# A change to a kernel

A Trainium2 kernel in Tile. Each change is traced through the code before it is run; then its result is given, and at the end why.

## The inputs

From the reference program:

~~~python
D_MODEL = 1024
BATCH = 1
SEQ = 1024
DEPTH = 2
N_MIXERS = 2
N_META = 16
POOL_WINDOWS = (2, 4, 8, 16)
N_POOL_GROUPS = len(POOL_WINDOWS)
POOL_GC = D_MODEL // N_POOL_GROUPS
HEAD_DIM = 64
N_HEADS = D_MODEL // (2 * HEAD_DIM)
V_DIM = 2 * HEAD_DIM
Q_BLOCK = 128
N_BUCKETS = 32
MAX_DISTANCE = 128
D_FF = ((8 * D_MODEL + 3 * 256 - 1) // (3 * 256)) * 256
N_POOL_LAYERS = (DEPTH + 1) // 2
N_ATTN_LAYERS = DEPTH // 2
RMS_EPS = 1e-6
NEG_INF = -1e30
kernel_name = "hybrid_pool_diffattn_swiglu"
_drawn_inputs = setup_inputs
def setup_inputs(seed: int = 0) -> dict:
    key = jax.random.key(seed)
    ks = jax.random.split(key, 20)
    f32 = jnp.float32
    nrm = lambda k, s, sc: jax.random.normal(k, s, f32) * sc
    D, F = D_MODEL, D_FF
    return {
        "x": nrm(ks[0], (BATCH, SEQ, D), 1.0),
        "meta_tokens": nrm(ks[1], (N_META, D), 1.0),
        "rel_bias": nrm(ks[2], (N_BUCKETS, N_HEADS), 0.5),
        "mix_norm_g": 1.0 + nrm(ks[3], (DEPTH, D), 0.05),
        "ffn_norm_g": 1.0 + nrm(ks[4], (DEPTH, D), 0.05),
        "pool_w": nrm(ks[5], (N_POOL_LAYERS, N_POOL_GROUPS, POOL_GC, POOL_GC), POOL_GC ** -0.5),
        "pool_scale": 1.0 + nrm(ks[6], (N_POOL_LAYERS, D), 0.1),
        "attn_w_qkv": nrm(ks[7], (N_ATTN_LAYERS, D, 3 * D), D ** -0.5),
        "attn_w_o": nrm(ks[8], (N_ATTN_LAYERS, D, D), D ** -0.5),
        "lambda_q1": nrm(ks[9], (N_ATTN_LAYERS, HEAD_DIM), 0.1),
        "lambda_k1": nrm(ks[10], (N_ATTN_LAYERS, HEAD_DIM), 0.1),
        "lambda_q2": nrm(ks[11], (N_ATTN_LAYERS, HEAD_DIM), 0.1),
        "lambda_k2": nrm(ks[12], (N_ATTN_LAYERS, HEAD_DIM), 0.1),
        "subln_g": 1.0 + nrm(ks[13], (N_ATTN_LAYERS, V_DIM), 0.05),
        "ffn_w_gate": nrm(ks[14], (DEPTH, D, F), D ** -0.5),
        "ffn_w_up": nrm(ks[15], (DEPTH, D, F), D ** -0.5),
        "ffn_w_down": nrm(ks[16], (DEPTH, F, D), F ** -0.5),
        "final_norm_g": 1.0 + nrm(ks[17], (D,), 0.05),
    }
def setup_inputs(seed=0):
    import zlib
    import numpy as np
    out = dict(_drawn_inputs(seed))
    spreads = {}
    factors = {}
    for name, (base, spread) in spreads.items():
        noise = np.random.default_rng([zlib.crc32(name.encode()), seed]).standard_normal(out[name].shape)
        drawn = base * np.exp(spread * noise) if base else spread * noise
        out[name] = __import__('jax').numpy.asarray(drawn.astype(out[name].dtype))
    for name, factor in factors.items():
        out[name] = (out[name] * factor).astype(out[name].dtype)
    return out
~~~

## The kernel

This version passes the check below. Parts that the changes do not touch are left out, as marked.

~~~python
import math
from contextlib import ExitStack
import numpy as np
import concourse.bass as bass
import concourse.tile as tile
from concourse import mybir
F32 = mybir.dt.float32
F32R = mybir.dt.float32r
AF = mybir.ActivationFunctionType
ALU = mybir.AluOpType
AX = mybir.AxisListType
P = 128
D = 1024
KT = D // P
N_META = 16
SEQ = 1024
L = SEQ + N_META
F = 2816
FT = F // P
NH = 8
HD = 64
WC = (348, 348, 344)
C0 = (0, 348, 696)
NCH = 3
WMAX = 348
HALO = 16
KB = 116
NKB = 9
NBUCK = 32
MAXDIST = 128
EPS = 1e-6
NEG = -1e30
LAMBDA_INIT = 0.8 - 0.6 * math.exp(-0.3 * 1)
BW = 240
NU = BW + P - 1
# ... lines 36 to 41 stand in the diff
        nc = self.nc
        self.const = ctx.enter_context(tc.tile_pool(name="const", bufs=1))
        self.xnp = ctx.enter_context(tc.tile_pool(name="xnp", bufs=6))
        self.wp = ctx.enter_context(tc.tile_pool(name="wp", bufs=4))
        self.psA = ctx.enter_context(tc.tile_pool(name="psA", bufs=2, space=bass.MemoryType.PSUM))
        self.psB = ctx.enter_context(tc.tile_pool(name="psB", bufs=4, space=bass.MemoryType.PSUM))
        c = self.const
        self.ident = c.tile([P, P], F32, name="ident")
        self.ones = c.tile([P, P], F32, name="ones")
        self.vec = c.tile([P, 49], F32, name="vec")
        self.eps = c.tile([P, 1], F32, name="eps")
        self.flip = c.tile([P, P], F32, name="flip")
# ... lines 54 to 59 stand in the diff
    def psb(self, nm):
# ... lines 61 to 67 stand in the diff
        nc.sync.dma_start(raw, src)
# ... lines 69 to 75 stand in the diff
        wh, wl = w
        xh, xl = x
# ... lines 78 to 124 stand in the diff
    def open_ffn_pools(self, ctx):
        tc = self.tc
        self.hp = ctx.enter_context(tc.tile_pool(name="hp", bufs=1, reuse_waits="tile"))
        self.dp = ctx.enter_context(tc.tile_pool(name="dp", bufs=4, reuse_waits="tile"))
        self.fp = ctx.enter_context(tc.tile_pool(name="fp", bufs=7, reuse_waits="tile"))
        self.tp = ctx.enter_context(tc.tile_pool(name="tp", bufs=2, reuse_waits="tile"))
    def mix_gen(self, c, mx, pw, r):
        nc = self.nc
        w = WC[c]
        h = self.hs[c]
        hr = self.xnp.tile([P, KT, WMAX + HALO], F32, tag="xx", name=f"hr_{c}")
# ... lines 136 to 140 left out
        src = {}
        def window(g):
            win = 2 << g
            eng = nc.gpsimd if g == 3 else nc.vector
# ... lines 145 to 166 left out
        for g in range(4):
# ... lines 168 to 175 left out
            for kk in range(2):
                k = 2 * g + kk
                t = x[:, kk, HALO : HALO + w]
                ph = self.fp.tile([P, WMAX], F32R, tag="ah", name=f"ph_{c}_{k}")
                pl = self.fp.tile([P, WMAX], F32R, tag="al", name=f"pl_{c}_{k}")
                nc.scalar.copy(ph[:, :w], t)
                eng = nc.gpsimd if kk and g < 3 else nc.vector
                eng.tensor_tensor(pl[:, :w], t, ph[:, :w].bitcast(F32), op=ALU.subtract)
                pp.append((ph[:, :w], pl[:, :w]))
            yield
            wv = [t.rearrange("p (g k n) -> p g k n", g=2, k=2) for t in pw[g // 2]]
            for mm in range(2):
                m = 2 * g + mm
                ps = self.psb(f"pm_{c}_{m}")
                for kk in range(2):
                    ww = [t[:, g % 2, kk, mm * P : mm * P + P] for t in wv]
# ... lines 192 to 198 stand in the diff
        def phase_a(f, c, g, u):
            a, b = rng[c]
            w = b - a
            xh, xl = xn[c]
            ps = self.psa(f"gu_{l}_{f}_{c}")
            for s, wt in ((0, g), (1, u)):
                for k in range(KT):
                    ww = [t[:, k * P : k * P + P] for t in wt]
# ... lines 207 to 215 stand in the diff
            nc.scalar.copy(ah[:, :w], at[:, :w])
            nc.vector.tensor_tensor(al[:, :w], at[:, :w], ah[:, :w].bitcast(F32), op=ALU.subtract)
            acts[f, c] = (ah[:, :w], al[:, :w])
        def phase_b(j, fs, c):
            a, b = rng[c]
            w = b - a
            h = self.hs[c]
            for m in range(KT):
                ps = self.psb(f"y_{l}_{j}_{c}_{m}")
                for i, f in enumerate(fs):
                    ww = [t[:, m * P : m * P + P] for t in down[f]]
                    self.mm3(ps[:, :w], ww, acts[f, c], i == 0, i == len(fs) - 1)
                nc.vector.tensor_tensor(h[:, m, a:b], h[:, m, a:b], ps[:, :w], op=ALU.add)
                yield
        def load_gu(f, eng=None):
            return (
                self.load_w(ap["gate"][l * FT + f], self.wp, f"g{l}_{f}", "w", eng),
                self.load_w(ap["up"][l * FT + f], self.wp, f"u{l}_{f}", "w", eng),
# ... lines 234 to 279 stand in the diff
        self.vdram = tc.dram_tile((NH, NU + 1), F32, name="vdram")
        self.lam = c.tile([P, 1], F32, name="lam")
        self.subg = c.tile([P, 1], F32, name="subg")
        with tc.tile_pool(name="su", bufs=1) as su:
            rb = su.tile([NBUCK + 1, NH], F32, name="rb")
            oh = su.tile([NBUCK + 1, NU + 1], F32, name="oh")
# ... lines 286 to 288 left out
            ps = self.psb("ps_bias")
            nc.tensor.matmul(ps[:NH, : NU + 1], rb, oh, start=True, stop=True)
            vs = su.tile([NH, NU + 1], F32, name="vs")
            nc.vector.tensor_copy(vs, ps[:NH, : NU + 1])
# ... lines 293 to 296 left out
            pr = su.tile([P, 2, HD], F32, name="pr")
# ... lines 298 to 303 left out
            nc.vector.scalar_tensor_tensor(self.lam, ex[:, 0:1], LAMBDA_INIT, ex[:, 1:2], op0=ALU.add, op1=ALU.subtract)
            nc.vector.tensor_scalar(self.subg, self.gcol("subg", 0), 1.0 - LAMBDA_INIT, None, op0=ALU.mult)
    def load_bias(self, h):
        raw = self.ap_pool.tile([P, BW], F32, tag="vt", bufs=2, name=f"braw_{h}")
        base = self.vdram[h : h + 1, :BW]
        src = bass.AP(tensor=base.tensor, offset=base.offset, ap=[[1, P], [1, BW]])
        self.nc.sync.dma_start(raw, src)
        ps = self.psb(f"bflip_{h}")
        self.nc.tensor.matmul(ps[:, :BW], self.flip, raw, start=True, stop=True)
        t = self.ap_pool.tile([P, BW], F32, tag="bias", name=f"bias_{h}")
        self.nc.scalar.copy(t, ps[:, :BW])
# ... lines 315 to 331 stand in the diff
        wt = s["w"][wi]
        if c == 1 and wi < 2:
            self.proj_w(h, s, wi + 1)
        a = N_META if (wi == 0 and c == 0) else 0
        b = WC[c]
        xh, xl = xn[c]
        ps = self.psb(f"pj_{h}_{wi}_{c}")
# ... lines 339 to 372 stand in the diff
        w = nk // nseg
        if nseg == 1:
            t = self.psa(f"s_{h}_{i}")
# ... lines 376 to 391 stand in the diff
        ssum = self.sp.tile([P, 2], F32, tag="ssum", name=f"ssum_{h}_{i}")
        E = []
        rs = self.sp.tile([P, 2], F32, tag="rs", name=f"rs_{h}_{i}")
        E = [None, None]
        for m in (1, 0):
            tail = main[m][:, nseg - 1, w - bw : w]
            nc.vector.tensor_tensor(tail, tail, bias, op=ALU.add)
            nm = negm[:, m : m + 1]
            nc.vector.tensor_reduce(nm, main[m], op=ALU.max, axis=AX.XY, negate=True)
            if k0:
                nm2 = self.sp.tile([P, 2], F32, tag="nm2", name=f"nm2_{h}_{m}")
# ... lines 403 to 409 stand in the diff
            if k0:
                s2 = self.sp.tile([P, 1], F32, tag="s2", name=f"s2_{h}_{m}")
                nc.scalar.activation(e[:, :k0], ovf[m], AF.Exp, bias=nm, accum_out=s2)
                nc.vector.tensor_tensor(sm, sm, s2, op=ALU.add)
            nc.vector.reciprocal(rs[:, m : m + 1], sm)
            if m:
                nc.vector.tensor_tensor(rs[:, 1:2], rs[:, 1:2], self.lam, op=ALU.mult)
                nc.gpsimd.tensor_scalar(e[:, :n], e[:, :n], rs[:, 1:2], 1.0, op0=ALU.mult, op1=ALU.mult)
            E[m] = e
        nc.vector.scalar_tensor_tensor(E[0][:, :n], E[0][:, :n], rs[:, 0:1], E[1][:, :n], op0=ALU.mult, op1=ALU.subtract)
        nb = -(-n // KB)
        end = min(nb * KB, L)
        if end > n:
            nc.gpsimd.memset(E[0][:, n:end], 0.0)
        return E[0]
    def flip_a(self, h, i, a):
# ... lines 426 to 433 stand in the diff
            for j, (kb, rows) in enumerate(grp):
                nc.tensor.transpose(pt[:rows, j, :], a[:, kb * KB : kb * KB + rows], self.ident)
            rows = grp[0][1]
            assert all(r == rows for _, r in grp)
            hv = ah[:rows, b0 : b0 + len(grp), :]
            nc.scalar.copy(hv, pt[:rows, : len(grp), :])
            nc.vector.tensor_tensor(al[:rows, b0 : b0 + len(grp), :], pt[:rows, : len(grp), :], hv.bitcast(F32), op=ALU.subtract)
        return ah, al
    def attend(self, h, s, i, aa, o8, ssq):
        nc = self.nc
# ... lines 444 to 462 stand in the diff
        nc.scalar.activation(sq, o8[:, i, :], AF.Square, accum_out=ssq[:, i : i + 1])
    def finish_head(self, h, o8, ssq):
        nc = self.nc
        st = self.sp.tile([P, 8], F32, tag="ost", name=f"ost_{h}")
        nc.scalar.activation(st, ssq, AF.Sqrt, bias=self.eps, scale=1.0 / (2 * HD))
        r8 = self.sp.tile([P, 8], F32, tag="r8", name=f"r8_{h}")
        nc.vector.reciprocal(r8, st)
        nc.gpsimd.tensor_tensor(o8, o8, r8.unsqueeze(2).to_broadcast([P, 8, P]), op=ALU.mult)
        return o8
    def store_head(self, h, o8, ox, rng):
        nc = self.nc
        if ox is None:
            oh = self.ap_pool.tile([P, SEQ], F32R, tag="oh", bufs=1, name=f"oh_{h}")
            ol = self.ap_pool.tile([P, SEQ], F32R, tag="ol", bufs=1, name=f"ol_{h}")
        for j in range(2):
            pt = self.psb(f"ot_{h}_{j}")
            for t in range(4):
                nc.tensor.transpose(pt[:, t * P : t * P + P], o8[:, 4 * j + t, :], self.ident)
            lo, hi = 512 * j, 512 * j + 512
            if ox is None:
                pieces = [(lo, hi, oh[:, lo:hi], ol[:, lo:hi])]
            else:
                pieces = []
                for c in range(NCH):
                    a, b = rng[c]
                    o = C0[c] + a - N_META
                    p0, p1 = max(lo, o), min(hi, o + b - a)
                    if p0 < p1:
                        pieces.append((p0, p1, *[t[:, NH - 1, a + p0 - o : a + p1 - o] for t in ox[c]]))
            for p0, p1, hv, lv in pieces:
                src = pt[:, p0 - lo : p1 - lo]
                nc.scalar.activation(hv, src, AF.Copy, scale=self.subg)
                nc.vector.scalar_tensor_tensor(lv, src, self.subg, hv.bitcast(F32), op0=ALU.mult, op1=ALU.subtract)
        if ox is None:
            nc.sync.dma_start(self.odram[h, 0], oh.bitcast(F32))
            nc.sync.dma_start(self.odram[h, 1], ol.bitcast(F32))
    def load_ox(self, c, rng):
        nc = self.nc
        a, b = rng[c]
        o = C0[c] + a - N_META
        pair = []
        for hl in range(2):
            t = self.xnp.tile([P, KT, WMAX + HALO], F32R, tag="xx", name=f"ox_{c}_{hl}")
            for h0, h1 in ((0, 6), (6, 7)):
# ... lines 507 to 601 stand in the diff
        tail = [(N_META, WC[0]), (0, WC[1]), (0, WC[2])]
        self.hdram = hdram = tc.dram_tile((NCH, P, KT, WMAX), F32, name="hdram")
        with ExitStack() as fctx:
            self.open_ffn_pools(fctx)
            self.hs = self.new_h("0")
            def load_x(c):
                src = ap["x"][:, KT * C0[c] : KT * (C0[c] + WC[c])].rearrange("p (k n) -> p k n", k=KT)
                for k0 in (0, 4):
                    nc.sync.dma_start(self.hs[c][:, k0 : k0 + 4, : WC[c]], src[:, k0 : k0 + 4, :])
            self.cnt = self.const.tile([P, 4, HALO], F32, name="cnt")
# ... lines 612 to 662 stand in the diff
    large = max_exact + (np.log(nf / np.float32(max_exact)) / np.float32(math.log(MAXDIST / max_exact)) * np.float32(NBUCK - max_exact)).astype(np.int32)
    large = np.minimum(large, NBUCK - 1)
    return np.where(n < max_exact, n, large)
def constants():
    onehot = np.zeros((NBUCK + 1, NU + 1), np.float32)
    delta = (NU - 1 - np.arange(NU)) - (P - 1)
    for x, d in enumerate(delta):
# ... lines 670 to 687 left out
def kernel(**inputs):
# ... lines 689 to 694 left out
    xt = np.concatenate([v["meta_tokens"], v["x"][0]], axis=0).T.reshape(KT, P, L).transpose(1, 0, 2)
    xt = np.concatenate([xt[:, :, C0[c] : C0[c] + WC[c]].reshape(P, -1) for c in range(NCH)], axis=1)
# ... lines 697 to 727 left out
~~~

## The check

Each version is built for the chip and then run in the instruction-level simulator with its race detector on. The run must end, and the outputs must be finite and agree with the reference within bounds. A version can fail by a data race, a semaphore race, a deadlock, NaN or inf, wrong values, a read of memory that it has not written, or a refusal by the build. The simulator fills memory that was never written with NaN and refuses most reads of bytes that still belong to an earlier tile. Tile gives a tile its slot at its first write; tiles of one tag take their slots in the order in which the code first writes them, while other ready work may be reordered; a deadlock over slots is found when the kernel is built. The race detector takes semaphore waits and drains, with what follows from them, as order. Queue order serves between TensorE's matmuls and transposes, except in the row-tile case below; on another engine it does not order a compute instruction's write after an earlier compute instruction's read, whatever the distance. It also counts as data races, when nothing orders them, two engines on one PSUM bank and 32-partition quadrant, reads included; two matmuls from different row tiles of one tiling mode into one bank and quadrant; and two Pool instructions in which different Q7 cores both read or both write the same 16 partitions, the cores being counted from each operand's start partition. A wait on an engine's compute instruction covers its earlier compute instructions. Most reads of SBUF or PSUM bytes last written under another tensor's name are refused, padding included.

## Change 1, to the kernel above

~~~diff
--- before.py
+++ after.py
@@ -36,6 +36,18 @@
 VCOLS = {"mix0": 0, "ffn0": 8, "mix1": 16, "ffn1": 24, "fin": 32, "pscale": 40, "subg": 48}
 def kblocks(n):
     return [(b, min(KB, L - b * KB)) for b in range(-(-n // KB))]
+def drain(*gens):
+    gens = list(gens)
+    while gens:
+        for g in list(gens):
+            if next(g, gens) is gens:
+                gens.remove(g)
+def fill(gen, n):
+    for _ in range(n):
+        next(gen, None)
+def seq(*gens):
+    for g in gens:
+        yield from g
 class Trunk:
     def __init__(self, ctx, tc, ap):
         self.ctx, self.tc, self.nc, self.ap = ctx, tc, tc.nc, ap
@@ -54,6 +66,7 @@
         nc.vector.memset(self.ones, 1.0)
         nc.vector.memset(self.eps, EPS)
         self.hs = None
+        self.pre = {0: {"w": {}}}
     def gcol(self, nm, k):
         o = VCOLS[nm] + k
         return self.vec[:, o : o + 1]
@@ -61,7 +74,7 @@
         return self.psB.tile([P, 512], F32, tag="b", name=nm)
     def psa(self, nm):
         return self.psA.tile([P, 2, 512], F32, tag="a", name=nm)
-    def load_w(self, src, pool, nm, tag, eng=None):
+    def load_w(self, src, pool, nm, tag, eng=None, pieces=1):
         nc = self.nc
         eng = eng or nc.vector
         raw = self.wp.tile([P, D], F32, tag="raw", bufs=2, name=f"raw_{nm}")
@@ -69,7 +82,9 @@
         wh = pool.tile([P, D], F32R, tag=f"{tag}h", name=f"{nm}_h")
         wl = pool.tile([P, D], F32R, tag=f"{tag}l", name=f"{nm}_l")
         nc.scalar.copy(wh, raw)
-        eng.tensor_tensor(wl, raw, wh.bitcast(F32), op=ALU.subtract)
+        step = D // pieces
+        for o in range(0, D, step):
+            eng.tensor_tensor(wl[:, o : o + step], raw[:, o : o + step], wh[:, o : o + step].bitcast(F32), op=ALU.subtract)
         return wh, wl
     def mm3(self, out, w, x, first, last):
         nc = self.nc
@@ -78,47 +93,62 @@
         nc.tensor.matmul(out, wh, xh, start=first, stop=False)
         nc.tensor.matmul(out, wh, xl, start=False, stop=False)
         nc.tensor.matmul(out, wl, xh, start=False, stop=last)
-    def rstd(self, h, a, b, nm, npe=2):
+    def rstd_gen(self, out, h, a, b, nm, lag=9):
         nc = self.nc
         w = b - a
-        ps = self.psb(f"ms_{nm}")
-        acc = self.tp.tile([P, WMAX], F32, tag="acc", name=f"acc_{nm}")
-        nacc = KT - npe
+        acc = self.tp.tile([P, WMAX], F32, tag="acc", bufs=3, name=f"acc_{nm}")
         for k in range(KT):
             sq = self.tp.tile([P, WMAX], F32, tag="sq", bufs=3, name=f"sq_{nm}_{k}")
             nc.scalar.activation(sq[:, :w], h[:, k, a:b], AF.Square)
-            if k >= nacc:
-                nc.tensor.matmul(ps[:, :w], self.ones, sq[:, :w], start=k == 0, stop=k == KT - 1)
-            elif k == 0:
+            if k == 0:
                 prev = sq
             else:
                 x = prev if k == 1 else acc
-                nc.gpsimd.tensor_tensor(acc[:, :w], x[:, :w], sq[:, :w], op=ALU.add)
-                if k == nacc - 1:
-                    nc.tensor.matmul(ps[:, :w], self.ones, acc[:, :w], start=True, stop=npe == 0)
-        nc.scalar.activation(acc[:, :w], ps[:, :w], AF.Sqrt, bias=self.eps, scale=1.0 / D)
-        r = self.tp.tile([P, WMAX], F32, tag="rstd", bufs=3, name=f"rstd_{nm}")
-        nc.vector.reciprocal(r[:, :w], acc[:, :w])
-        return r
-    def norm_gen(self, out, h, c, a, b, g, nm, npe=2, npool=3):
+                eng = nc.gpsimd if lag else nc.vector
+                eng.tensor_tensor(acc[:, :w], x[:, :w], sq[:, :w], op=ALU.add)
+        for _ in range(lag):
+            yield
+        ps = self.psb(f"ms_{nm}")
+        blk = [(j, min(KB, w - j)) for j in range(0, w, KB)]
+        ncol = len(blk)
+        rows = min(n for _, n in blk)
+        st = self.tp.tile([P, 2, 4], F32, tag="st", bufs=2, name=f"st_{nm}")
+        for j, (o, n) in enumerate(blk):
+            nc.tensor.matmul(ps[:n, j : j + 1], acc[:, o : o + n], self.ones[:, 0:1], start=True, stop=True)
+        parts = [(0, ncol, KB)] if rows == KB else [(0, ncol - 1, KB), (ncol - 1, ncol, rows)]
+        for c0, c1, n in parts:
+            nc.scalar.activation(st[:n, 0, c0:c1], ps[:n, c0:c1], AF.Sqrt, bias=self.eps[:n], scale=1.0 / D)
+            nc.vector.reciprocal(st[:n, 1, c0:c1], st[:n, 0, c0:c1])
+        yield
+        pr = self.psb(f"mr_{nm}")
+        for j, (o, n) in enumerate(blk):
+            nc.tensor.matmul(pr[:, o : o + n], st[:n, 1, j : j + 1].to_broadcast([n, P]), self.ident[:n, :n], start=True, stop=True)
+        nc.scalar.copy(acc[:, :w], pr[:, :w])
+        out[nm] = acc
+    def rstd(self, h, a, b, nm, lag=0):
+        out = {}
+        drain(self.rstd_gen(out, h, a, b, nm, lag))
+        return out[nm]
+    def norm_gen(self, out, h, c, a, b, g, nm, lag=9, npool=3):
         nc = self.nc
         w = b - a
-        r = self.rstd(h, a, b, nm, npe)
+        o = {}
+        yield from self.rstd_gen(o, h, a, b, nm, lag)
+        r = o[nm]
         yield
         xh = self.xnp.tile([P, KT, WMAX + HALO], F32R, tag="xx", name=f"xh_{nm}")
         xl = self.xnp.tile([P, KT, WMAX + HALO], F32R, tag="xx", name=f"xl_{nm}")
         for k in range(KT):
-            t = self.tp.tile([P, WMAX], F32, tag="sq", bufs=3, name=f"xt_{nm}_{k}")
+            t = self.tp.tile([P, WMAX], F32, tag="xt", bufs=3, name=f"xt_{nm}_{k}")
             nc.vector.scalar_tensor_tensor(t[:, :w], h[:, k, a:b], self.gcol(g, k), r[:, :w], op0=ALU.mult, op1=ALU.mult)
             nc.scalar.copy(xh[:, k, a:b], t[:, :w])
             eng = nc.gpsimd if (k % 2 == 1 and k // 2 < npool) else nc.vector
             eng.tensor_tensor(xl[:, k, a:b], t[:, :w], xh[:, k, a:b].bitcast(F32), op=ALU.subtract)
             yield
         out[c] = (xh, xl)
-    def norm_split(self, h, c, a, b, g, nm, npe=2, npool=3):
+    def norm_split(self, h, c, a, b, g, nm, lag=9, npool=3):
         out = {}
-        for _ in self.norm_gen(out, h, c, a, b, g, nm, npe, npool):
-            pass
+        drain(self.norm_gen(out, h, c, a, b, g, nm, lag, npool))
         return out[c]
     def new_h(self, nm):
         return [self.hp.tile([P, KT, WMAX], F32, tag=f"h{c}", name=f"h{c}_{nm}") for c in range(NCH)]
@@ -192,7 +222,7 @@
                     self.mm3(ps[:, :w], ww, pp[kk], kk == 0, kk == 1)
                 nc.vector.scalar_tensor_tensor(h[:, m, :w], ps[:, :w], self.gcol("pscale", m), h[:, m, :w], op0=ALU.mult, op1=ALU.add)
             yield
-    def ffn(self, l, xn, rng, done, head=None, hook=None, nf=2):
+    def ffn(self, l, xn, rng, done, head=None, hook=None, tailhook=None, nf=2):
         nc, ap = self.nc, self.ap
         chunks = [list(range(i, min(i + nf, FT))) for i in range(0, FT, nf)]
         acts, down = {}, {}
@@ -207,9 +237,9 @@
                     self.mm3(ps[:, s, :w], ww, (xh[:, k, a:b], xl[:, k, a:b]), k == 0, k == KT - 1)
                     if k % 2:
                         yield
-            st = self.tp.tile([P, WMAX], F32, tag="silu", name=f"s_{l}_{f}_{c}")
+            st = self.tp.tile([P, WMAX], F32, tag="silu", bufs=3, name=f"s_{l}_{f}_{c}")
             nc.scalar.activation(st[:, :w], ps[:, 0, :w], AF.Silu)
-            at = self.tp.tile([P, WMAX], F32, tag="act", name=f"a_{l}_{f}_{c}")
+            at = st
             nc.vector.tensor_tensor(at[:, :w], ps[:, 1, :w], st[:, :w], op=ALU.mult)
             ah = self.fp.tile([P, WMAX], F32R, tag="ah", name=f"ah_{l}_{f}_{c}")
             al = self.fp.tile([P, WMAX], F32R, tag="al", name=f"al_{l}_{f}_{c}")
@@ -234,46 +264,37 @@
             )
         def load_d(f, eng=None):
             down[f] = self.load_w(ap["down"][l * FT + f], self.dp, f"d{l}_{f}", "d", eng)
-        def run(*gens):
-            gens = list(gens)
-            while gens:
-                for g in list(gens):
-                    if next(g, self) is self:
-                        gens.remove(g)
-        def seq(*gens):
-            for g in gens:
-                yield from g
         for j, fs in enumerate(chunks):
             first, last = j == 0, j == len(chunks) - 1
             if first or last:
-                eng = nc.gpsimd if first else None
+                eng = None
                 ws = {f: load_gu(f, eng) for f in fs}
                 for f in fs:
                     load_d(f, eng)
             if first:
                 for c in range(NCH):
                     main = seq(*[phase_a(f, c, *ws[f]) for f in fs], phase_b(j, fs, c))
-                    run(main, *([head(c + 1)] if head and c + 1 < NCH else []))
+                    drain(main, *([head(c + 1)] if head and c + 1 < NCH else []))
                 if hook:
                     hook()
             elif last:
-                for c in range(NCH):
-                    run(*[seq(*[phase_a(f, c, *ws[f]) for f in fs])])
-                    if c == 1:
-                        run(phase_b(j, fs, 0))
-                        done(0)
-                        run(phase_b(j, fs, 1))
-                        done(1)
-                run(phase_b(j, fs, NCH - 1))
-                done(NCH - 1)
+                aa = [seq(*[phase_a(f, c, *ws[f]) for f in fs]) for c in range(NCH)]
+                bb = [phase_b(j, fs, c) for c in range(NCH)]
+                drain(seq(aa[0], aa[1], bb[0]))
+                drain(bb[1], done(0))
+                drain(aa[2], done(1))
+                if tailhook:
+                    tailhook()
+                drain(bb[2])
+                drain(done(2))
             else:
                 for f in fs:
                     ws = load_gu(f)
                     load_d(f)
                     for c in range(NCH):
-                        run(phase_a(f, c, *ws))
+                        drain(phase_a(f, c, *ws))
                 for c in range(NCH):
-                    run(phase_b(j, fs, c))
+                    drain(phase_b(j, fs, c))
     def setup_bias(self):
         nc, ap, tc = self.nc, self.ap, self.tc
         c = self.const
@@ -315,17 +336,16 @@
         return t
     def attn_prep(self, h):
         s = self.pre.pop(h, {"w": {}})
-        s["bias"] = self.load_bias(h)
         pl = self.ap_pool
-        s["qh"] = pl.tile([P, L], F32R, tag="qh", name=f"qh_{h}")
-        s["ql"] = pl.tile([P, L], F32R, tag="ql", name=f"ql_{h}")
-        s["kh"] = pl.tile([P, L], F32R, tag="kh", name=f"kh_{h}")
+        for m in range(2):
+            s["qs", m] = pl.tile([P, SEQ], F32R, tag=f"qs{m}", name=f"qs{m}_{h}")
+            s["kd", m] = pl.tile([P, L], F32R, tag=f"kd{m}", name=f"kd{m}_{h}")
         s["kl"] = pl.tile([P, L], F32R, tag="kl", name=f"kl_{h}")
         s["vhl"] = pl.tile([KB, NKB, 2 * P], F32R, tag="vhl", name=f"vhl_{h}")
         return s
     def proj_w(self, h, s, wi):
         if wi not in s["w"]:
-            s["w"][wi] = self.load_w(self.ap["wqkv"][wi * NH + h], self.wp, f"w{wi}_{h}", "w")
+            s["w"][wi] = self.load_w(self.ap["wqkv"][wi * NH + h], self.wp, f"w{wi}_{h}", "w", self.nc.gpsimd if h else None, 4)
     def proj_step(self, h, s, xn, step):
         nc, ap = self.nc, self.ap
         wi, c = divmod(step, NCH)
@@ -339,34 +359,60 @@
         for k in range(KT):
             ww = [t[:, k * P : k * P + P] for t in wt]
             self.mm3(ps[:, : b - a], ww, (xh[:, k, a:b], xl[:, k, a:b]), k == 0, k == KT - 1)
+            if k % 2:
+                yield
         o, w = C0[c] + a, b - a
+        half = [slice(HD * m, HD * m + HD) for m in range(2)]
         if wi == 0:
-            qh, ql = s["qh"][:, o : o + w], s["ql"][:, o : o + w]
-            nc.scalar.activation(qh, ps[:, :w], AF.Copy, scale=HD ** -0.5)
-            nc.vector.scalar_tensor_tensor(ql, ps[:, :w], HD ** -0.5, qh.bitcast(F32), op0=ALU.mult, op1=ALU.subtract)
+            o -= N_META
+            sc = HD ** -0.5
+            for m in range(2):
+                own, oth = half[m], half[1 - m]
+                q = s["qs", m]
+                nc.scalar.activation(q[own, o : o + w], ps[own, :w], AF.Copy, scale=sc)
+                nc.vector.scalar_tensor_tensor(q[oth, o : o + w], ps[own, :w], sc, q[own, o : o + w].bitcast(F32), op0=ALU.mult, op1=ALU.subtract)
         elif wi == 1:
-            kh, kl = s["kh"][:, o : o + w], s["kl"][:, o : o + w]
-            nc.scalar.copy(kh, ps[:, :w])
-            nc.vector.tensor_tensor(kl, ps[:, :w], kh.bitcast(F32), op=ALU.subtract)
+            for m in range(2):
+                own, oth = half[m], half[1 - m]
+                k = s["kd", m]
+                nc.scalar.copy(k[own, o : o + w], ps[own, :w])
+                nc.vector.tensor_tensor(s["kl"][own, o : o + w], ps[own, :w], k[own, o : o + w].bitcast(F32), op=ALU.subtract)
+            if c == NCH - 1:
+                for m in range(2):
+                    own, oth = half[m], half[1 - m]
+                    k = s["kd", m].bitcast(F32)
+                    nc.sync.dma_start(k[oth, :], k[own, :])
         else:
             vt = self.ap_pool.tile([P, WMAX], F32, tag="vt", bufs=2, name=f"vt_{h}_{c}")
             nc.scalar.copy(vt[:, :w], ps[:, :w])
-            pt = self.psb(f"vtr_{h}_{c}").rearrange("p (b n) -> p b n", n=P)
-            bl = kblocks(L)[3 * c : 3 * c + 3]
-            for i, (kb, rows) in enumerate(bl):
-                nc.tensor.transpose(pt[:rows, i, :], vt[:, i * KB : i * KB + rows], self.ident)
-            full = 3 if c < 2 else 2
-            parts = [(0, full, KB)] + ([(2, 3, L - 8 * KB)] if c == 2 else [])
-            for i0, i1, rows in parts:
-                vh = s["vhl"][:rows, 3 * c + i0 : 3 * c + i1, 0:P]
-                vl = s["vhl"][:rows, 3 * c + i0 : 3 * c + i1, P : 2 * P]
-                nc.scalar.copy(vh, pt[:rows, i0:i1, :])
-                nc.vector.tensor_tensor(vl, pt[:rows, i0:i1, :], vh.bitcast(F32), op=ALU.subtract)
+            s["vt", c] = vt
+    def v_split(self, h, s, c):
+        nc = self.nc
+        vt = s.pop(("vt", c))
+        pt = self.psb(f"vtr_{h}_{c}").rearrange("p (b n) -> p b n", n=P)
+        for i, (kb, rows) in enumerate(kblocks(L)[3 * c : 3 * c + 3]):
+            nc.tensor.transpose(pt[:rows, i, :], vt[:, i * KB : i * KB + rows], self.ident)
+        full = 3 if c < 2 else 2
+        parts = [(0, full, KB)] + ([(2, 3, L - 8 * KB)] if c == 2 else [])
+        for i0, i1, rows in parts:
+            vh = s["vhl"][:rows, 3 * c + i0 : 3 * c + i1, 0:P]
+            vl = s["vhl"][:rows, 3 * c + i0 : 3 * c + i1, P : 2 * P]
+            nc.scalar.copy(vh, pt[:rows, i0:i1, :])
+            nc.vector.tensor_tensor(vl, pt[:rows, i0:i1, :], vh.bitcast(F32), op=ALU.subtract)
+    def proj_gen(self, h, s, xn, order):
+        for wi, c in order:
+            drain(self.proj_step(h, s, xn, wi * NCH + c))
+            yield
+        while True:
+            yield
+    def v_pending(self, h, s):
+        for c in range(NCH):
+            if ("vt", c) in s:
+                self.v_split(h, s, c)
     def scores(self, h, s, i):
         nc = self.nc
         pl = self.ap_pool
         n = N_META + P * (i + 1)
-        q0 = N_META + P * i
         nk = n if i < 7 else n - N_META
         k0 = n - nk
         nseg = 1 if nk <= 512 else 2
@@ -376,16 +422,23 @@
             main = [t[:, m : m + 1, :w] for m in range(2)]
         else:
             main = [self.psa(f"s{m}_{h}_{i}")[:, :, :w] for m in range(2)]
-        ovf = [self.psb(f"so{m}_{h}")[:, :N_META] for m in range(2)] if k0 else None
-        def score(outs, ka, kb):
-            for pi, (qq, kk) in enumerate((("qh", "kh"), ("qh", "kl"), ("ql", "kh"))):
-                for m in range(2):
-                    r = slice(HD * m, HD * m + HD)
-                    nc.tensor.matmul(outs[m], s[qq][r, q0 : q0 + P], s[kk][r, ka:kb], start=pi == 0, stop=pi == 2)
+        if k0:
+            ovf = [self.psb(f"so{m}_{h}")[:, :N_META] for m in range(2)]
+        qsl = slice(P * i, P * i + P)
+        def score(out, m, ka, kb, low):
+            r = slice(HD * m, HD * m + HD)
+            if low:
+                nc.tensor.matmul(out, s["qs", m][r, qsl], s["kl"][r, ka:kb], start=False, stop=True)
+            else:
+                nc.tensor.matmul(out, s["qs", m][:, qsl], s["kd", m][:, ka:kb], start=True, stop=False)
         for g in range(nseg):
-            score([main[m][:, g, :] for m in range(2)], k0 + g * w, k0 + (g + 1) * w)
+            for low in (False, True):
+                for m in (1, 0):
+                    score(main[m][:, g, :], m, k0 + g * w, k0 + (g + 1) * w, low)
         if k0:
-            score(ovf, 0, N_META)
+            for m in (1, 0):
+                for low in (False, True):
+                    score(ovf[m], m, 0, N_META, low)
         bw = min(BW, n)
         bias = s["bias"][:, BW - bw :]
         negm = self.sp.tile([P, 2], F32, tag="negm", name=f"negm_{h}_{i}")
@@ -403,7 +456,7 @@
                 nc.vector.tensor_reduce(nm2[:, 0:1], ovf[m], op=ALU.max, axis=AX.X, negate=True)
                 nc.vector.tensor_tensor(nm2[:, 1:2], nm2[:, 0:1], nm, op=ALU.min)
                 nm = nm2[:, 1:2]
-            e = pl.tile([P, NKB * KB], F32, tag=f"e{m}", name=f"e{m}_{h}_{i}")
+            e = pl.tile([P, NKB * KB], F32, tag=f"e{m}", bufs=2 - m, name=f"e{m}_{h}_{i}")
             ev = e[:, k0:n].rearrange("p (g w) -> p g w", g=nseg)
             sm = ssum[:, m : m + 1]
             nc.scalar.activation(ev, main[m], AF.Exp, bias=nm, accum_out=sm)
@@ -426,8 +479,8 @@
         nc = self.nc
         n = N_META + P * (i + 1)
         bl = kblocks(n)
-        ah = self.ap_pool.tile([KB, NKB, P], F32R, tag="ath", name=f"ath_{h}_{i}")
-        al = self.ap_pool.tile([KB, NKB, P], F32R, tag="atl", name=f"atl_{h}_{i}")
+        ah = self.ap_pool.tile([KB, NKB, P], F32R, tag="ath", bufs=1, name=f"ath_{h}_{i}")
+        al = self.ap_pool.tile([KB, NKB, P], F32R, tag="atl", bufs=1, name=f"atl_{h}_{i}")
         for b0 in range(0, len(bl), 4):
             grp = bl[b0 : b0 + 4]
             pt = self.psb(f"at_{h}_{i}_{b0}").rearrange("p (b n) -> p b n", n=P)
@@ -444,19 +497,15 @@
         ah, al = aa
         bl = kblocks(N_META + P * (i + 1))
         po = self.psb(f"o_{h}_{i}")
-        for j, (kb, rows) in enumerate(bl):
-            v = s["vhl"][:rows, kb, :]
-            last = j == len(bl) - 1
-            def full(stop):
-                nc.tensor.matmul(po[:, : 2 * P], ah[:rows, kb, :], v, start=j == 0, stop=stop)
-            def part():
-                nc.tensor.matmul(po[:, :P], al[:rows, kb, :], v[:, :P], start=False, stop=False)
-            if last:
-                part()
-                full(True)
-            else:
-                full(False)
-                part()
+        nl = len(bl) - 1
+        def full(j):
+            kb, rows = bl[j]
+            nc.tensor.matmul(po[:, : 2 * P], ah[:rows, kb, :], s["vhl"][:rows, kb, :], start=j == 0, stop=j == nl)
+        for j in range(nl):
+            full(j)
+        for kb, rows in bl:
+            nc.tensor.matmul(po[:, :P], al[:rows, kb, :], s["vhl"][:rows, kb, :P], start=False, stop=False)
+        full(nl)
         nc.scalar.copy(o8[:, i, :], po[:, P : 2 * P])
         nc.vector.tensor_tensor(o8[:, i, :], po[:, :P], o8[:, i, :], op=ALU.add)
         sq = self.sp.tile([P, P], F32, tag="osq", bufs=1, name=f"osq_{h}_{i}")
@@ -507,95 +556,126 @@
                 nc.sync.dma_start(t[:, h0:h1, a:b].bitcast(F32), self.odram[h0:h1, hl, :, o : o + b - a].rearrange("h p n -> p h n"))
             pair.append(t)
         return pair
-    def wo_early(self, m, ox, rng):
+    def wo_early_gen(self, oxs, rng):
         nc = self.nc
         a, b = rng[0]
         w = b - a
-        wt = self.load_w(self.ap["wo"][m], self.wp, f"woe_{m}", "w", nc.gpsimd)
-        hx = self.ap_pool.tile([P, WMAX], F32, tag="hx", name=f"hx_{m}")
-        nc.sync.dma_start(hx[:, :w], self.hdram[0, :, m, a:b])
-        ps = self.psb(f"woe_{m}")
-        for k in range(NH - 1):
-            ww = [t[:, k * P : k * P + P] for t in wt]
-            self.mm3(ps[:, :w], ww, [t[:, k, a:b] for t in ox], k == 0, k == NH - 2)
-        nc.vector.tensor_tensor(hx[:, :w], hx[:, :w], ps[:, :w], op=ALU.add)
-        nc.sync.dma_start(self.hdram[0, :, m, a:b], hx[:, :w])
+        for m in range(KT):
+            wt = self.load_w(self.ap["wo"][m], self.wp, f"woe_{m}", "w", nc.gpsimd if m % 2 else nc.vector)
+            hx = self.ap_pool.tile([P, WMAX], F32, tag="hx", name=f"hx_{m}")
+            nc.sync.dma_start(hx[:, :w], self.hdram[0, :, m, a:b])
+            ps = self.psb(f"woe_{m}")
+            ox = oxs[0]
+            for k in range(NH - 1):
+                ww = [t[:, k * P : k * P + P] for t in wt]
+                self.mm3(ps[:, :w], ww, [t[:, k, a:b] for t in ox], k == 0, k == NH - 2)
+                if k in (1, 3):
+                    yield
+            nc.vector.tensor_tensor(hx[:, :w], hx[:, :w], ps[:, :w], op=ALU.add)
+            nc.sync.dma_start(self.hdram[0, :, m, a:b], hx[:, :w])
+            yield
     def attention(self, xn, rng):
         tc = self.tc
         self.odram = tc.dram_tile((NH, 2, P, SEQ), F32, name="odram")
         with tc.tile_pool(name="att", bufs=2, reuse_waits="tile") as apool, tc.tile_pool(name="att_s", bufs=4, reuse_waits="tile") as sp:
             self.ap_pool, self.sp = apool, sp
-            self.pre = {}
             cur = self.attn_prep(0)
-            for wi in range(3):
-                self.proj_w(0, cur, wi)
-            for c in range(NCH):
-                for wi in range(3):
-                    self.proj_step(0, cur, xn, wi * NCH + c)
+            pj = self.proj_gen(0, cur, xn, [(wi, c) for c in range(NCH) for wi in range(3)])
+            for n in range(3 * NCH + 1):
+                next(pj)
+                if n % 3 == 0:
+                    self.v_pending(0, cur)
+            cur["bias"] = self.load_bias(0)
             a = self.scores(0, cur, 0)
-            pend = None
-            ox = None
+            prev = None
+            ox = []
             for h in range(NH):
-                nxt = self.attn_prep(h + 1) if h + 1 < NH else None
-                if h == 0:
-                    self.proj_w(1, nxt, 0)
+                nxt = None
+                if h + 1 < NH:
+                    nxt = self.attn_prep(h + 1)
+                    if h == 0:
+                        self.proj_w(1, nxt, 0)
+                    filler = self.proj_gen(h + 1, nxt, xn, [(wi, c) for wi in range(3) for c in range(NCH)])
+                    plan = [1, 1, 1, 1, 1, 1, 1, 2]
+                else:
+                    filler = self.wo_early_gen(ox, rng)
+                    plan = [0, 0, 0, 4, 4, 4, 4, 4]
                 o8 = apool.tile([P, 8, P], F32, tag="o8", name=f"o8_{h}")
                 ssq = sp.tile([P, 8], F32, tag="ssq", name=f"ssq_{h}")
                 for i in range(8):
+                    n = plan[i]
                     if i < 7:
                         an = self.scores(h, cur, i + 1)
                     elif nxt is not None:
                         an = self.scores(h + 1, nxt, 0)
+                    if nxt is not None:
+                        self.v_pending(h + 1, nxt)
+                    elif i == 0:
+                        self.v_pending(h, cur)
+                    fill(filler, n)
+                    if prev is not None:
+                        self.attend(*prev)
+                        if prev[2] == 7:
+                            self.finish_head(prev[0], *prev[4:])
                     aa = self.flip_a(h, i, a)
-                    if i == 6 and h + 2 < NH:
+                    if i == 1 and h:
+                        self.store_head(h - 1, prev_o8, None, rng)
+                    if i == 2 and nxt is None:
+                        ox.append(self.load_ox(0, rng))
+                    if i == 4 and nxt is not None:
+                        nxt["bias"] = self.load_bias(h + 1)
+                    if i == 5 and h + 2 < NH:
                         self.pre[h + 2] = {"w": {}}
                         self.proj_w(h + 2, self.pre[h + 2], 0)
-                    if nxt is not None:
-                        self.proj_step(h + 1, nxt, xn, i)
-                        if i == 7:
-                            self.proj_step(h + 1, nxt, xn, 8)
-                    elif i >= 2:
-                        if i == 2:
-                            ox = [self.load_ox(c, rng) for c in range(NCH)]
-                        self.wo_early(i - 2, ox[0], rng)
-                    self.attend(h, cur, i, aa, o8, ssq)
+                    prev = (h, cur, i, aa, o8, ssq)
                     a = an
-                    if i == 1 and pend is not None:
-                        self.store_head(*pend, None, rng)
-                self.finish_head(h, o8, ssq)
-                pend = (h, o8)
+                prev_o8 = o8
                 cur = nxt
-            for m in (6, 7):
-                self.wo_early(m, ox[0], rng)
-            self.store_head(*pend, ox, rng)
+            fill(filler, 2)
+            self.attend(*prev)
+            self.finish_head(prev[0], *prev[4:])
+            fill(filler, 99)
+            for c in range(1, NCH):
+                ox.append(self.load_ox(c, rng))
+            self.store_head(NH - 1, prev_o8, ox, rng)
         return ox
-    def wo_tail(self, ox, rng):
-        nc, ap = self.nc, self.ap
-        wr = self.load_w(ap["wo7"], self.wp, "wo7", "w")
+    def wo_gen(self, c, ms, ox, rng, ws):
+        nc = self.nc
+        a, b = rng[c]
+        w = b - a
+        h = self.hs[c]
+        for m in ms:
+            if m not in ws:
+                pool, tag = (self.wp, "w") if m < 4 else (self.dp, "d")
+                ws[m] = self.load_w(self.ap["wo"][m], pool, f"wo_{m}", tag)
+            ps = self.psb(f"wo_{c}_{m}")
+            for k in range(KT):
+                ww = [t[:, k * P : k * P + P] for t in ws[m]]
+                self.mm3(ps[:, :w], ww, [t[:, k, a:b] for t in ox[c]], k == 0, k == KT - 1)
+                if k % 4 == 3:
+                    yield
+            nc.vector.tensor_tensor(h[:, m, a:b], h[:, m, a:b], ps[:, :w], op=ALU.add)
+    def wo_last(self, ox, rng):
+        nc = self.nc
+        wr = self.load_w(self.ap["wo7"], self.dp, "wo7", "d")
         a, b = rng[0]
         w = b - a
+        h = self.hs[0]
+        yield
         for m in range(KT):
             ps = self.psb(f"wot_{m}")
             self.mm3(ps[:, :w], [t[:, m * P : m * P + P] for t in wr], [t[:, NH - 1, a:b] for t in ox[0]], True, True)
-            h = self.hs[0]
             nc.vector.tensor_tensor(h[:, m, a:b], h[:, m, a:b], ps[:, :w], op=ALU.add)
-        xn = [self.norm_split(self.hs[0], 0, a, b, "ffn1", "f10")]
-        ws = []
-        for m in range(KT):
-            pool, tag = (self.wp, "w") if m < 4 else (self.dp, "d")
-            ws.append(self.load_w(ap["wo"][m], pool, f"wo_{m}", tag))
-        for c in range(1, NCH):
-            a, b = rng[c]
-            w = b - a
-            h = self.hs[c]
-            for m in range(KT):
-                ps = self.psb(f"wo_{c}_{m}")
-                for k in range(KT):
-                    ww = [t[:, k * P : k * P + P] for t in ws[m]]
-                    self.mm3(ps[:, :w], ww, [t[:, k, a:b] for t in ox[c]], k == 0, k == KT - 1)
-                nc.vector.tensor_tensor(h[:, m, a:b], h[:, m, a:b], ps[:, :w], op=ALU.add)
-            xn.append(self.norm_split(h, c, a, b, "ffn1", f"f1{c}"))
-        return xn
+            if m % 2:
+                yield
+    def wo_tail(self, ox, rng):
+        xn, ws = {}, {}
+        def norm(c):
+            return self.norm_gen(xn, self.hs[c], c, *rng[c], "ffn1", f"f1{c}")
+        drain(self.wo_gen(1, range(0, 3), ox, rng, ws))
+        drain(self.wo_gen(1, range(3, 8), ox, rng, ws), seq(self.wo_last(ox, rng), norm(0)))
+        drain(self.wo_gen(2, range(0, 8), ox, rng, ws), norm(1))
+        return xn, norm(2)
     def run(self):
         nc, tc, ap = self.nc, self.tc, self.ap
         full = [(0, w) for w in WC]
@@ -612,51 +692,62 @@
             warm = self.const.tile([P, 1], F32, name="warm")
             nc.scalar.activation(warm, self.eps, AF.Sqrt)
             load_x(0)
+            nc.sync.dma_start(self.ident, ap["ident"])
             nc.sync.dma_start(self.vec, ap["vecs"])
             nc.sync.dma_start(self.cnt, ap["cnt"])
             pw = [self.load_w(ap["pw"][j], self.dp, f"pw{j}", "d") for j in range(2)]
             load_x(1)
             load_x(2)
-            nc.sync.dma_start(self.ident, ap["ident"])
             nc.sync.dma_start(self.flip, ap["flip"])
             xn0, xn1 = {}, {}
             mctx = ExitStack()
             mx = mctx.enter_context(tc.tile_pool(name="mx", bufs=2, reuse_waits="tile"))
-            rs = {0: self.rstd(self.hs[0], 0, WC[0], "m00", KT)}
+            rs = {0: self.rstd(self.hs[0], 0, WC[0], "m00")}
             def head(c):
                 w = WC[c]
                 yield from self.mix_gen(c, mx, pw, rs[c])
-                yield from self.norm_gen(xn0, self.hs[c], c, 0, w, "ffn0", f"f0{c}", KT)
+                yield from self.norm_gen(xn0, self.hs[c], c, 0, w, "ffn0", f"f0{c}", 0 if c == 0 else 3)
             def hook():
                 mctx.close()
                 self.setup_bias()
             def done(c):
-                xn1[c] = self.norm_split(self.hs[c], c, 0, WC[c], "mix1", f"m1{c}")
+                yield from self.norm_gen(xn1, self.hs[c], c, 0, WC[c], "mix1", f"m1{c}")
                 nc.sync.dma_start(hdram[c, :, :, : WC[c]], self.hs[c][:, :, : WC[c]])
             for n, _ in enumerate(head(0)):
                 if n in (3, 6):
                     c = n // 3
-                    rs[c] = self.rstd(self.hs[c], 0, WC[c], f"m0{c}", KT)
-            self.ffn(0, xn0, full, done, head, hook)
-        xn = [xn1[c] for c in range(NCH)]
-        ox = self.attention(xn, tail)
+                    rs[c] = self.rstd(self.hs[c], 0, WC[c], f"m0{c}", 1)
+            def tailhook():
+                for wi in range(3):
+                    self.proj_w(0, self.pre[0], wi)
+            self.ffn(0, xn0, full, done, head, hook, tailhook)
+        ox = self.attention(xn1, tail)
         with ExitStack() as fctx:
             self.open_ffn_pools(fctx)
             self.hs = self.new_h("1")
-            for c in range(NCH):
+            for c in (1, 0, 2):
                 nc.sync.dma_start(self.hs[c][:, :, : WC[c]], hdram[c, :, :, : WC[c]])
-            xn1 = self.wo_tail(ox, tail)
+            xn1, side = self.wo_tail(ox, tail)
             def final(c):
                 a, b = tail[c]
                 w = b - a
                 h = self.hs[c]
-                r = self.rstd(h, a, b, f"fin{c}", KT if c == NCH - 1 else 2)
+                ro = {}
+                yield from self.rstd_gen(ro, h, a, b, f"fin{c}", 0 if c == NCH - 1 else 9)
+                r = ro[f"fin{c}"]
+                yield
                 o = C0[c] + a - N_META
                 for k in range(KT):
-                    nc.vector.scalar_tensor_tensor(h[:, k, a:b], h[:, k, a:b], self.gcol("fin", k), r[:, :w], op0=ALU.mult, op1=ALU.mult)
+                    hk = h[:, k, a:b]
+                    if k in (1, 4):
+                        nc.scalar.activation(hk, hk, AF.Copy, scale=self.gcol("fin", k))
+                        nc.gpsimd.tensor_tensor(hk, hk, r[:, :w], op=ALU.mult)
+                    else:
+                        nc.vector.scalar_tensor_tensor(hk, hk, self.gcol("fin", k), r[:, :w], op0=ALU.mult, op1=ALU.mult)
+                    yield
                     if k % 2:
                         nc.sync.dma_start(ap["out"].rearrange("(k p) n -> p k n", p=P)[:, k - 1 : k + 1, o : o + w], h[:, k - 1 : k + 1, a:b])
-            self.ffn(1, xn1, tail, final)
+            self.ffn(1, xn1, tail, final, lambda c: side if c == 1 else iter(()))
 def t5_bucket(n):
     max_exact = NBUCK // 2
     nf = np.maximum(n, max_exact).astype(np.float32)
~~~

### Trace

**Step 1. Hunks in order.**
- `drain`, `fill`, `seq` are now generator helpers at module level, and `self.pre = {0: ...}` is new.
- `load_w` takes `pieces`.
- `rstd_gen` replaces `rstd`. It writes column sums into `ps`, takes roots in `st`, and broadcasts through `pr` back into `acc`.
- `norm_gen` uses tag "xt", and `at = st` reuses the silu tile.
- The last chunk of `ffn` is reordered, with `tailhook` added.
- `attn_prep` has qs0/qs1, kd0/kd1, kl. `proj_step` becomes a generator, and V is parked in `s["vt", c]`.
- `v_split`, `proj_gen`, `v_pending` are new.
- `scores` uses stacked operands, and `e1`, `ath`, `atl` drop to one slot.
- `attend` is reordered, and `attention` is pipelined with `prev` and `plan`.
- `wo_gen`, `wo_last`, `wo_tail`, `run` and `final` are rewritten.

**Step 2. rstd shapes.** For w=348 `blk` is 116, 116, 116; for 344 the last is 112; for 332 it is 100. The first matmul gives [n,1] from `acc[:, o:o+n]` and `ones[:, 0:1]`. Repeated `start=True` in one bank clears bits, not data, as the Trainium skill's PSUM page states, and no column accumulates. `parts` reads only written rows. The second matmul contracts n rows of `st` with `ident[:n,:n]`, giving r on all partitions. Is `ident` written by then? `nc.sync.dma_start(self.ident, ap["ident"])` precedes `rstd(..., "m00")`, so yes.

**Step 3. acc slots.** The order is m00, m01, m02, f00, f01, f02 on three slots. f00 needs m00, whose last reader, `mix_gen(0)`, is emitted first. f01 follows `mix_gen(1)`, and f02 follows `mix_gen(2)`. No slot cycle appears.

**Step 4. Last ffn chunk.** `aa[0], aa[1], bb[0]` hold four "ah" tiles of seven, and `aa[2]` adds two after bb[0] has freed two. `done(0)` needs two "xx" slots, free once aa[0] is emitted; `done(1)` needs those of aa[1]. `done(0)` reads h0 after bb[0]. `tailhook` takes three "w" slots after aa[2], the last reader of the four. `attn_prep(0)` pops the same dict, so the weights carry over.

**Step 5. Space in attention.** q/k tiles go from 8×4160=33280 to 4×4096+6×4160=41344 bytes, +8064. `e1` loses 4192 (4176 padded to a multiple of 32), and ath/atl lose 2×4608=9216. The net is −5344 bytes, below the passing version.

**Step 6. Scores.** `qs[m]` has high on its own half and low on the other; `kd[m]` has high K on both halves after the DMA `k[oth, :] <- k[own, :]`. The full product gives qh·kh + ql·kh, and the second matmul adds qh·kl. Query offsets are 0..332, 332..680, 680..1024, covering 1024. The half-array matmuls for m=1 and m=0 write different banks: `main[m]` is one bank of `t`, or its own tile. Could row tiles meet in one bank? Each `score` output is fixed to one m, so only row tile m and full-array matmuls touch it.

**Step 7. V of head 0.** Order is (wi, c) with c outer, ten `next` calls. Calls n=0..8 run the steps; `v_pending` runs at n=0, 3, 6, 9. V of c=0 is parked at n=2 and split at n=3; c=1 at n=5, split at 6; c=2 at n=8, split at 9. `vhl_0` is fully written.

**Step 8. V of head 1, run inside h=0.** `plan` is [1,1,1,1,1,1,1,2], wi outer. i=0..5 run steps 0..5 (Q and K). i=6 runs step 6 and parks ("vt",0). At i=7, `scores(1, nxt, 0)` reads complete Q and K, then `v_pending(1, nxt)` splits c=0 only. Then `fill(filler, 2)` runs steps 7 and 8, parking ("vt",1) and ("vt",2). Who splits those two?

**Step 9. Following h=1.** `cur` is now head 1's dict, and `nxt = self.attn_prep(2)` is a new one. At i=0 the code is:
`if nxt is not None: self.v_pending(h + 1, nxt)`
`elif i == 0: self.v_pending(h, cur)`.
`nxt` is not None for h=0..6, so the second arm is reached only at h=7. At h=1 the first arm inspects head 2's dict, which holds no "vt" keys at i=0. Nothing else calls `v_split`; `attend` and `flip_a` do not. So vt_1_1 and vt_1_2 are never transposed, and blocks 3..8 of `vhl_1` are never written. The same holds for heads 2 to 6. Head 7 is served by the `elif` arm.

**Step 10. The first read.** For h=1, i=0: n=144, two blocks. i=1: n=272, three blocks, kb=0..2, all written. i=2: n=400, `-(-400//116)`=4 blocks, so `full(3)` in `attend` reads `s["vhl"][:rows, 3, :]`. `vhl_1` is the second tile of a two-slot tag, so its slot was never held by `vhl_0`. Blocks 3..8 hold fill NaN or bytes of the closed ffn pools. Either is a read of memory that this tile did not write. From head 2 on the slot would hold an earlier head's V, equally refused.

**Step 11. Does "vt" deadlock first?** Tag "vt" has two slots. Unsplit tiles have no reader after their write, so they are released; `braw` at i=4 is written and read at once. At h=7, i=0 both are split before another "vt" write. No cycle.

**Step 12. Remaining pipeline.** `attend(*prev)` precedes `flip_a`, so one `ath` slot suffices. `e0` needs two and has two. `finish_head` of h−1 falls at i=0 and `store_head` at i=1, before `load_ox` at i=2 of h=7, and `wo_early_gen` first reads `oxs[0]` at i=3. In the tail, `side` supplies xn1[2] as head during c=1, before c=2.

**Step 13. Weighing.** The missing V splits for heads 1 to 6 are certain on every schedule, as no printed line writes those blocks. They are met at the attention product of head 1, query block 2. The build, slots, norm and scores show no earlier fault. The forecast is a refused read of unwritten `vhl` blocks; NaN or wrong values in the output would be its consequence if the read were let through.

Verdict before the run: it reads memory that it has not written, or goes out of bounds (chance of passing: 3 in 100).

### Result

The version read memory that it had not written, or went out of bounds.

~~~text
RuntimeError: Attempt to read data for sbuf tensor vhl_1_7644 (id: 688) accessed memory that's potentially conflicting with
  - d0_18_l_5962 (line 83, 
~~~

## Trying a fix

Steps 8 to 10 found this: `vhl_1_7644` is the read tile, and `d0_18_l_5962` is the closed pool's tile, reported with line 83, whose bytes remain in the unwritten blocks; the message is cut there. The current head's pending V must be split at `i == 0` for every head.

~~~diff
--- before.py
+++ after.py
@@ -609,8 +609,8 @@
                     elif nxt is not None:
                         an = self.scores(h + 1, nxt, 0)
+                    if i == 0:
+                        self.v_pending(h, cur)
                     if nxt is not None:
                         self.v_pending(h + 1, nxt)
-                    elif i == 0:
-                        self.v_pending(h, cur)
                     fill(filler, n)
                     if prev is not None:
~~~

Heads 1 to 7 now split chunks 1 and 2 before `attend` reads block 3, so all nine `vhl` blocks are written. The parked pair fills the two "vt" slots, and both are read before the next write of that tag. Each split takes one "b" bank briefly, and SBUF space is unchanged. The remaining risk is a fault in head 7 or the tail that the early stop hid; the slot orders there look free of cycles. Chance of passing: 86 in 100.

The patched version passed the check.

The patched version passed, which confirms that the missing splits were the fault and that head 7 and the tail hid no second one that the check sees; it was not run on a chip. The patch cures the fault. Nothing of the change is given up, since at `i == 0` the next head has nothing parked. Another place to mend, not run, would be directly after `fill(filler, n)` at i=7, where the last two pieces are parked.

## Why change 1 failed

The deciding rule comes from the check and the message: most reads of bytes that still belong to an earlier tile are refused, and this matmul's read of `vhl_1` was one of them. Before the change, one `proj_step` call copied a V chunk into `vt`, transposed it and wrote its `vhl` blocks, so no piece could outlive the step.

A chip would be harmed too (not run): by the code, six heads would multiply attention weights by leftover bytes.

The trace in hindsight. The forecast was right. Steps 8 to 10 decided it. Three side claims are false. Step 10, under "The first read", names `full(3)`; the loop `for kb, rows in bl:` stands before `full(nl)`, so its `al` matmul reads block 3 earlier. Also in step 10: "From head 2 on the slot would hold an earlier head's V"; with two alternating slots, heads 3 and 5 reuse the slot of `vhl_1`, whose blocks 3 to 8 never received any V. Step 12: "as head during c=1"; `head(c + 1)` equals `head(1)` beside the main generator of c=0, so `side` drains there. The message settles what step 10 left open between fill and closed ffn bytes. The pass of the patched version bears out step 13, which saw no earlier fault in the build, slots, norm and scores.

To carry over. When a software pipeline parks work in a per-head dict and finishes it later, list every parked key at the head boundary and check that a reachable branch consumes it from `cur` before the first read, for a middle head as well as the first and last.
